# A change to a kernel

A Trainium2 kernel in Tile for eight cores. Each change is traced through the code before it is run; then its result is given, and at the end why.

## The inputs

From the reference program:

~~~python
D_MODEL = 1024
BATCH = 1
SEQ = 256
DEPTH = 2
N_MIXERS = 2
N_CONV_LAYERS = (DEPTH + 1) // 2
N_DELTA_LAYERS = DEPTH // 2
RMS_EPS = 1e-6
LN_EPS = 1e-5
CONV_WIDTH = 31
N_HEADS = 8
HEAD_DIM = D_MODEL // N_HEADS
KEY_DIM = N_HEADS * HEAD_DIM
VAL_DIM = N_HEADS * HEAD_DIM
QKV_DIM = 2 * KEY_DIM + VAL_DIM
N_DIRS = 2
IN_PROJ_DIM = QKV_DIM + VAL_DIM + 2 * N_DIRS * N_HEADS
SHORT_CONV = 5
CHUNK = 64
D_FF = ((8 * D_MODEL // 3 + 127) // 128) * 128
N_EXPERTS = 8
TOP_K = 2
D_FF_EXPERT = 7 * D_MODEL // 2
kernel_name = "hybrid_conformer_gdn_moe_encoder"
~~~

The reference program's inputs, by name, type and shape, before any split over the cores:

~~~text
x: bfloat16 [1, 256, 1024]
mix_norm: bfloat16 [2, 1024]
ffn_norm: bfloat16 [2, 1024]
cf_pw1_w: bfloat16 [1, 1024, 2048]
cf_pw1_b: bfloat16 [1, 2048]
cf_dw_w: bfloat16 [1, 31, 1024]
cf_dw_b: bfloat16 [1, 1024]
cf_ln_g: bfloat16 [1, 1024]
cf_ln_b: bfloat16 [1, 1024]
cf_pw2_w: bfloat16 [1, 1024, 1024]
cf_pw2_b: bfloat16 [1, 1024]
ffn_w_gate: bfloat16 [1, 1024, 2816]
ffn_w_up: bfloat16 [1, 1024, 2816]
ffn_w_down: bfloat16 [1, 2816, 1024]
gdn_w_in: bfloat16 [1, 1024, 4128]
gdn_conv_w: bfloat16 [1, 5, 3072]
gdn_a_log: bfloat16 [1, 2, 8]
gdn_dt_bias: bfloat16 [1, 2, 8]
gdn_o_norm: bfloat16 [1, 128]
gdn_w_out: bfloat16 [1, 1024, 1024]
moe_router: bfloat16 [1, 1024, 8]
moe_w_gate: bfloat16 [1, 8, 1024, 3584]
moe_w_up: bfloat16 [1, 8, 1024, 3584]
moe_w_down: bfloat16 [1, 8, 3584, 1024]
final_norm: bfloat16 [1024]
~~~

## The kernel

This version passes the check below.

~~~python
import numpy as np
from concourse import mybir
import concourse.bass as bass
BF = mybir.dt.bfloat16
F32 = mybir.dt.float32
FR = mybir.dt.float32r
HF = mybir.dt.float16
AF = mybir.ActivationFunctionType
OP = mybir.AluOpType
AX = mybir.AxisListType
ALL8 = ("core_a", "core_b", "hbm")
G = [list(range(8))]
P = 128
def input_shard_spec():
    return {
        "x": (None, ALL8, None),
        "cf_dw_w": (None, None, ALL8),
        "cf_dw_b": (None, ALL8),
        "ffn_w_gate": (None, None, ALL8),
        "ffn_w_up": (None, None, ALL8),
        "ffn_w_down": (None, ALL8, None),
        "gdn_a_log": (None, None, ALL8),
        "gdn_dt_bias": (None, None, ALL8),
        "moe_w_gate": (None, "hbm", None, ("core_a", "core_b")),
        "moe_w_up": (None, "hbm", None, ("core_a", "core_b")),
        "moe_w_down": (None, "hbm", ("core_a", "core_b"), None),
    }
F32C = ("ident", "uf", "ub")
def _consts():
    p = np.arange(P)[:, None]
    f = np.arange(P)[None, :]
    mats = {
        "ident": (p == f),
        "ones": np.ones((P, P)),
        "uf": (p <= f),
        "ub": (p >= f),
        "nsf": -1.0 * (f < p),
        "nsb": -1.0 * (f > p),
        "b16": (p // 16 == f // 16),
        "o32": (p // 32 == f // 32) & (p // 16 != f // 16),
        "o64": (p // 64 == f // 64) & (p // 32 != f // 32),
        "o128": (p // 64 != f // 64),
    }
    names = list(mats)
    arr = [np.concatenate([np.asarray(mats[n], np.float32) for n in names if (n in F32C) == w], axis=1) for w in (True, False)]
    sel = np.zeros((8, 2, 4, P), np.float32)
    for g in range(2):
        for i in range(4):
            sel[g * 4 + i, g, i, :] = 1.0
    import ml_dtypes
    arr[1] = arr[1].astype(ml_dtypes.bfloat16)
    return names, arr, sel.reshape(8, 2 * 4 * P)
def kernel(tc, ins, outs):
    nc = tc.nc
    V, S, T, GP, SY = nc.vector, nc.scalar, nc.tensor, nc.gpsimd, nc.sync
    pid = nc.partition_id()
    out = outs[0]
    names, carr, sarr = _consts()
    cdram = [nc.inline_tensor(carr[0], "kconstsf"), nc.inline_tensor(carr[1], "kconstsb")]
    sdram = nc.inline_tensor(sarr, "ksel")
    from contextlib import ExitStack
    es = ExitStack()
    with es:
        cp = es.enter_context(tc.sbuf_pool(name="cp", bufs=1))
        wl = es.enter_context(tc.sbuf_pool(name="wl", bufs=1))
        ac = es.enter_context(tc.sbuf_pool(name="ac", bufs=1))
        pp = es.enter_context(tc.psum_pool(name="pp", bufs=8))
        mid_cm = tc.sbuf_pool(name="mid", bufs=1, side=None)
        mid = mid_cm.__enter__()
        early = tc.sbuf_pool(name="early", bufs=1)
        ew = early.__enter__()
        def bank(name, dt=F32):
            return pp.tile([P, 512 if dt == F32 else 1024], dt, name=name, tag="b")
        def allgather(dst, src):
            with tc.collective(replica_groups=G, shared_outs=[dst], sems=1) as cc:
                (r,) = cc.sems
                cc.remote_dma_broadcast_einops(dst, src, remote_sem=r, repeat="R p f -> S p R f")
                cc.wait_inc(r, 16, acquire=[dst])
        def alltoall(dst, src):
            with tc.collective(replica_groups=G, shared_outs=[dst], sems=1) as cc:
                (r,) = cc.sems
                cc.remote_dma_broadcast_einops(dst, src, remote_sem=r, rearrange="R p S f -> S p R f")
                cc.wait_inc(r, 16, acquire=[dst])
        C = {}
        for w in range(2):
            nn = [n for n in names if (n in F32C) == (w == 0)]
            cst = cp.tile([P, len(nn) * P], F32 if w == 0 else BF, name="cst%d" % w)
            GP.dma_start(out=cst[:], in_=cdram[w][:, :])
            for i, n in enumerate(nn):
                C[n] = cst[:, i * P:(i + 1) * P]
        xs = cp.tile([32, 1024], BF, name="xs")
        S.dma_start(out=xs[:], in_=ins["x"][0])
        rows = cp.tile([P, P], BF, name="rows")
        V.memset(rows[:], 0.0)
        def k8(ap):
            return ap.rearrange("l (k p) -> (l k) p", p=P)
        S.dma_start(out=rows[0:16, :], in_=k8(ins["mix_norm"][:, :]))
        S.dma_start(out=rows[16:32, :], in_=k8(ins["ffn_norm"][:, :]))
        GP.dma_start(out=rows[32:40, :], in_=k8(ins["cf_ln_g"][:, :]))
        GP.dma_start(out=rows[40:48, :], in_=k8(ins["cf_ln_b"][:, :]))
        GP.dma_start(out=rows[48:56, :], in_=k8(ins["cf_pw2_b"][:, :]))
        GP.dma_start(out=rows[56:64, :], in_=ins["final_norm"][:].rearrange("(k p) -> k p", p=P))
        S.dma_start(out=rows[64:65, :], in_=ins["cf_dw_b"][:, :])
        pb = ins["cf_pw1_b"][:, :]
        S.dma_start(out=rows[65:66, :], in_=pb[:, bass.ds(pid * P, P)])
        S.dma_start(out=rows[66:67, :], in_=pb[:, bass.ds(pid * P + 1024, P)])
        S.dma_start(out=rows[82:113, :], in_=ins["cf_dw_w"][0])
        for j in range(3):
            S.dma_start(out=rows[67 + 5 * j:72 + 5 * j, :],
                        in_=ins["gdn_conv_w"][0][:, bass.ds(pid * P + j * 1024, P)])
        pw1 = ew.tile([P, 8, 256], BF, name="pw1")
        pw1v = ins["cf_pw1_w"][0].rearrange("(k p) n -> p k n", p=P)
        SY.dma_start(out=pw1[:, :, 0:P], in_=pw1v[:, :, bass.ds(pid * P, P)])
        SY.dma_start(out=pw1[:, :, P:256], in_=pw1v[:, :, bass.ds(pid * P + 1024, P)])
        pw2 = ew.tile([P, 8, 1024], BF, name="pw2")
        pw2v = ins["cf_pw2_w"][0].rearrange("(k p) n -> p k n", p=P)
        for k in range(0, 8, 2):
            SY.dma_start(out=pw2[:, k:k + 2, :], in_=pw2v[:, k:k + 2, :])
        fg = ew.tile([P, 8, 352], BF, name="fg")
        fu = ew.tile([P, 8, 352], BF, name="fu")
        for (t, n) in ((fg, "ffn_w_gate"), (fu, "ffn_w_up")):
            v = ins[n][0].rearrange("(k p) n -> p k n", p=P)
            for k in range(0, 8, 4):
                SY.dma_start(out=t[:, k:k + 4, :], in_=v[:, k:k + 4, :])
        fd = ew.tile([P, 3, 1024], BF, name="fd")
        FK = (128, 128, 96)
        for k in range(3):
            SY.dma_start(out=fd[:FK[k], k, :], in_=ins["ffn_w_down"][0, k * P:k * P + FK[k], :])
        win = mid.tile([P, 8, 4, P], BF, name="win")
        winv = ins["gdn_w_in"][0].rearrange("(k p) n -> p k n", p=P)
        for j in range(4):
            SY.dma_start(out=win[:, :, j, :], in_=winv[:, :, bass.ds(pid * P + j * 1024, P)])
        wg = mid.tile([P, 8, 32], BF, name="wg")
        SY.dma_start(out=wg[:], in_=winv[:, :, 4096:4128])
        S.dma_start(out=rows[113:114, :], in_=ins["gdn_o_norm"][:, :])
        al = cp.tile([P, 2], BF, name="al")
        SY.dma_start(out=al[:], in_=ins["gdn_a_log"][0].rearrange("d h -> (d h)").partition_broadcast(P))
        dtb = cp.tile([P, 2], BF, name="dtb")
        SY.dma_start(out=dtb[:], in_=ins["gdn_dt_bias"][0].rearrange("d h -> (d h)").partition_broadcast(P))
        rt = cp.tile([P, 8, 8], BF, name="rt")
        SY.dma_start(out=rt[:], in_=ins["moe_router"][0].rearrange("(k p) e -> p k e", p=P))
        wout = mid.tile([P, 8, 1024], BF, name="wout")
        woutv = ins["gdn_w_out"][0].rearrange("(k p) n -> p k n", p=P)
        for k in range(0, 8, 2):
            SY.dma_start(out=wout[:, k:k + 2, :], in_=woutv[:, k:k + 2, :])
        MW = {}
        def load_moe(pool, e, which):
            if which == "d":
                t = pool.tile([P, 7, 1024], BF, name="md%d" % e)
                v = ins["moe_w_down"][0, e].rearrange("(k p) n -> p k n", p=P)
                for k in range(7):
                    SY.dma_start(out=t[:, k, :], in_=v[:, k, :])
            else:
                t = pool.tile([P, 8, 896], BF, name="m%s%d" % (which, e))
                v = ins["moe_w_gate" if which == "g" else "moe_w_up"][0, e].rearrange("(k p) n -> p k n", p=P)
                for k in range(0, 8, 2):
                    SY.dma_start(out=t[:, k:k + 2, :], in_=v[:, k:k + 2, :])
            MW[(e, which)] = t
        for e, w in ((0, "g"), (0, "u"), (0, "d"), (1, "g"), (1, "u"), (1, "d"), (2, "g")):
            load_moe(wl, e, w)
        identb = cp.tile([P, P], BF, name="identb")
        V.tensor_copy(identb[:], C["ident"])
        identh = cp.tile([P, P], HF, name="identh")
        V.tensor_copy(identh[:], C["ident"])
        ident256 = cp.tile([P, P], BF, name="ident256")
        V.tensor_scalar(out=ident256[:], in0=C["ident"], scalar1=256.0, scalar2=None, op0=OP.mult)
        onesb = cp.tile([P, P], BF, name="onesb")
        V.tensor_copy(onesb[:], C["ones"])
        identr = cp.tile([P, P], FR, name="identr")
        V.tensor_copy(identr[:], C["ident"])
        colp = bank("colp", BF)
        T.transpose(colp[:, 0:P], rows[:], identb[:])
        cols = cp.tile([P, P], F32, name="cols")
        V.tensor_copy(cols[:], colp[:, 0:P])
        nrm = cp.tile([P, 40], F32, name="nrm")
        V.tensor_scalar(out=nrm[:, 0:32], in0=cols[:, 0:32], scalar1=32.0, scalar2=None, op0=OP.mult)
        V.tensor_scalar(out=nrm[:, 32:40], in0=cols[:, 56:64], scalar1=32.0, scalar2=None, op0=OP.mult)
        diag = ew.tile([P, 31, P], BF, name="diag")
        for k in range(31):
            eng = V
            eng.tensor_scalar(out=diag[:, k, :], in0=identb[:], scalar1=cols[:, 82 + k:83 + k], scalar2=None, op0=OP.mult)
        diag2 = mid.tile([P, 15, P], BF, name="diag2")
        for k in range(15):
            eng = V
            eng.tensor_scalar(out=diag2[:, k, :], in0=identb[:], scalar1=cols[:, 67 + k:68 + k], scalar2=None, op0=OP.mult)
        xtp = bank("xtp", BF)
        for k in range(8):
            T.transpose(xtp[:, k * 32:(k + 1) * 32], xs[:, k * P:(k + 1) * P], identb[0:32, 0:32])
        x0 = ac.tile([P, 8, 32], F32, name="x0")
        V.tensor_copy(x0[:].rearrange("p a b -> p (a b)"), xtp[:, 0:256])
        epsb = cp.tile([P, 4], F32, name="epsb")
        for i, v in enumerate((1024.0 * 1e-6, 1e-5, 1e-6, 1.0)):
            V.memset(epsb[:, i:i + 1], v)
        def V_r(o, i, ei):
            S.activation(out=o, in_=i, func=AF.Ln, bias=epsb[:, ei:ei + 1])
            S.activation(out=o, in_=o, func=AF.Exp, scale=-0.5)
        def rms_stats(xt, tag):
            sq = ac.tile([P, 8, 32], BF, name="sq" + tag, tag="sq")
            S.activation(out=sq[:], in_=xt[:], func=AF.Square)
            ps = bank("st" + tag)
            for k in range(8):
                T.matmul(ps[:, 0:32], lhsT=onesb[:], rhs=sq[:, k, :], start=(k == 0), stop=(k == 7))
            r = ac.tile([P, 32], F32, name="r" + tag, tag="r")
            V_r(r[:], ps[:, 0:32], 0)
            return r
        def rmsnorm(xt, g0, tag, dt=HF):
            xg = ac.tile([P, 8, 32], F32, name="xg" + tag, tag="xg")
            V.tensor_tensor(out=xg[:], in0=xt[:], in1=nrm[:, g0:g0 + 8].unsqueeze(2).to_broadcast([P, 8, 32]), op=OP.mult)
            r = rms_stats(xt, tag)
            h = ac.tile([P, 8, 32], dt, name="h" + tag, tag="h")
            V.tensor_tensor(out=h[:], in0=xg[:], in1=r[:].unsqueeze(1).to_broadcast([P, 8, 32]), op=OP.mult)
            return h
        def gather_h(h, tag):
            ha = ac.tile([P, 8, 256], HF, name="ha" + tag, tag="ha", bufs=2)
            allgather(ha[:], h[:].rearrange("p a b -> p (a b)"))
            return ha[:].rearrange("p r (k t) -> p r k t", k=8)
        def hk(ha, k, t0=0, t1=8):
            return ha[:, t0:t1, k, :]
        h0 = rmsnorm(x0, 0, "0")
        ha = gather_h(h0, "0")
        pa, pbk = bank("pa"), bank("pbk")
        for k in range(8):
            T.matmul(pa[:, 0:256], lhsT=pw1[:, k, 0:P], rhs=hk(ha, k), start=(k == 0), stop=(k == 7))
        for k in range(8):
            T.matmul(pbk[:, 0:256], lhsT=pw1[:, k, P:256], rhs=hk(ha, k), start=(k == 0), stop=(k == 7))
        hb = ew.tile([P, 1], F32, name="hb")
        V.tensor_scalar(out=hb[:], in0=cols[:, 66:67], scalar1=0.5, scalar2=None, op0=OP.mult)
        sg = ew.tile([P, 256], F32, name="sg", tag="sg")
        S.activation(out=sg[:], in_=pbk[:, 0:256], func=AF.Tanh, bias=hb[:], scale=0.5)
        V.tensor_scalar(out=sg[:], in0=sg[:], scalar1=0.5 * 2.0 ** -6, scalar2=0.5 * 2.0 ** -6, op0=OP.mult, op1=OP.add)
        up = ew.tile([P, 256 + 30], HF, name="up")
        V.memset(up[:], 0.0)
        V.scalar_tensor_tensor(out=up[:, 15:271], in0=pa[:, 0:256], scalar=cols[:, 65:66], in1=sg[:], op0=OP.add, op1=OP.mult)
        pc = bank("pc")
        for k in range(31):
            T.matmul(pc[:, 0:256], lhsT=diag[:, k, :], rhs=up[:, k:k + 256], start=(k == 0), stop=(k == 30))
        cv = ew.tile([P, 8, 32], F32, name="cv", tag="cv")
        V.tensor_scalar(out=cv[:].rearrange("p a b -> p (a b)"), in0=pc[:, 0:256], scalar1=2.0 ** 6, scalar2=cols[:, 64:65], op0=OP.mult, op1=OP.add)
        cr = ew.tile([P, 8, 64], BF, name="cr")
        crx = ew.tile([P, 8, 32], F32, name="crx")
        alltoall(crx[:], cv[:])
        V.tensor_copy(cr[:, :, 0:32], crx[:])
        S.activation(out=cr[:, :, 32:64], in_=crx[:], func=AF.Square)
        pst = bank("pst")
        for k in range(8):
            T.matmul(pst[:, 0:64], lhsT=onesb[:], rhs=cr[:, k, :], start=(k == 0), stop=(k == 7))
        mom = ew.tile([P, 64], F32, name="mom")
        V.tensor_scalar(out=mom[:], in0=pst[:, 0:64], scalar1=1.0 / 1024, scalar2=None, op0=OP.mult)
        var = ew.tile([P, 32], F32, name="var")
        V.tensor_tensor(out=var[:], in0=mom[:, 0:32], in1=mom[:, 0:32], op=OP.mult)
        V.tensor_tensor(out=var[:], in0=mom[:, 32:64], in1=var[:], op=OP.subtract)
        rstd = ew.tile([P, 32], F32, name="rstd")
        V.tensor_scalar(out=var[:], in0=var[:], scalar1=0.0, scalar2=None, op0=OP.max)
        V_r(rstd[:], var[:], 1)
        ln = ew.tile([P, 8, 32], F32, name="ln", tag="sg")
        def b8(ap):
            return ap.unsqueeze(1).to_broadcast([P, 8, 32])
        def bt(ap):
            return ap.unsqueeze(2).to_broadcast([P, 8, 32])
        V.tensor_tensor(out=ln[:], in0=crx[:], in1=b8(mom[:, 0:32]), op=OP.subtract)
        V.tensor_tensor(out=ln[:], in0=ln[:], in1=b8(rstd[:]), op=OP.mult)
        V.tensor_tensor(out=ln[:], in0=ln[:], in1=bt(cols[:, 32:40]), op=OP.mult)
        V.tensor_tensor(out=ln[:], in0=ln[:], in1=bt(cols[:, 40:48]), op=OP.add)
        S.activation(out=ln[:], in_=ln[:], func=AF.Silu)
        sv = ew.tile([P, 8, 64], BF, name="sv")
        V.tensor_copy(sv[:, :, 0:32], ln[:])
        V.tensor_tensor(out=sv[:, :, 32:64], in0=ln[:], in1=sv[:, :, 0:32], op=OP.subtract)
        xb0 = ew.tile([P, 8, 32], F32, name="xb0", tag="cv")
        V.tensor_tensor(out=xb0[:], in0=x0[:], in1=bt(cols[:, 48:56]), op=OP.add)
        def sq_matmul(w, rhs_of_k, name, base, xn):
            ps = bank(name)
            for m in range(8):
                for k in range(8):
                    T.matmul(ps[:, m * 64:(m + 1) * 64], lhsT=w[:, k, m * P:(m + 1) * P], rhs=rhs_of_k(k), start=(k == 0), stop=(k == 7))
            v = ps[:].rearrange("p (m a t) -> p m a t", m=8, a=2)
            V.tensor_tensor(out=xn[:], in0=v[:, :, 0, :], in1=base[:], op=OP.add)
            V.tensor_tensor(out=xn[:], in0=v[:, :, 1, :], in1=xn[:], op=OP.add)
        x1 = ac.tile([P, 8, 32], F32, name="x1")
        sq_matmul(pw2, lambda k: sv[:, k, :], "pw2o", xb0, x1)
        h1 = rmsnorm(x1, 16, "1")
        ha = gather_h(h1, "1")
        hf = ew.tile([P, 3, 256], HF, name="hf")
        for m in range(3):
            M = FK[m]
            pg, pu = bank("pg%d" % m), bank("pu%d" % m)
            for k in range(8):
                T.matmul(pg[:M, 0:256], lhsT=fg[:, k, m * P:m * P + M], rhs=hk(ha, k), start=(k == 0), stop=(k == 7))
            for k in range(8):
                T.matmul(pu[:M, 0:256], lhsT=fu[:, k, m * P:m * P + M], rhs=hk(ha, k), start=(k == 0), stop=(k == 7))
            sl = ew.tile([P, 256], F32, name="sl%d" % m, tag="sl", bufs=2)
            S.activation(out=sl[:M], in_=pg[:M, 0:256], func=AF.Silu)
            V.scalar_tensor_tensor(out=hf[:M, m, :], in0=sl[:M], scalar=2.0 ** -6, in1=pu[:M, 0:256], op0=OP.mult, op1=OP.mult)
        def reduce_partials(banks_of, xprev, tag, pre):
            snd = ac.tile([P, 8, 8, 32], HF, name="snd" + tag, tag="ha", bufs=2)
            for d2 in range(4):
                ps = banks_of(d2)
                for j in range(2):
                    d = d2 * 2 + j
                    src = ps[:, j * 256:(j + 1) * 256].rearrange("p (s t) -> p s t", s=8)
                    if j:
                        V.tensor_scalar(out=snd[:, :, d, :], in0=src, scalar1=pre, scalar2=None, op0=OP.mult)
                    else:
                        S.activation(out=snd[:, :, d, :], in_=src, func=AF.Copy, scale=pre)
            rcv = ac.tile([P, 8, 256], HF, name="rcv" + tag, tag="ha", bufs=2)
            alltoall(rcv[:], snd[:].rearrange("p s a b -> p s (a b)"))
            ps = bank("sum" + tag)
            for r in range(8):
                T.matmul(ps[:, 0:256], lhsT=ident256[:], rhs=rcv[:, r, :], start=(r == 0), stop=(r == 7))
            xn = ac.tile([P, 8, 32], F32, name="xn" + tag, tag="xn", bufs=2)
            V.tensor_tensor(out=xn[:], in0=ps[:, 0:256].rearrange("p (a b) -> p a b", a=8), in1=xprev[:], op=OP.add)
            return xn
        def ffn_down(d2):
            ps = bank("fdn%d" % d2)
            for j in range(2):
                d = d2 * 2 + j
                for k in range(3):
                    T.matmul(ps[:, j * 256:(j + 1) * 256], lhsT=fd[:FK[k], k, d * P:(d + 1) * P], rhs=hf[:FK[k], k, :], start=(k == 0), stop=(k == 2))
            return ps
        x2 = reduce_partials(ffn_down, x1, "f", 2.0 ** -2)
        early.__exit__(None, None, None)
        gdn_cm = tc.sbuf_pool(name="gdn", bufs=1)
        gd = gdn_cm.__enter__()
        h2 = rmsnorm(x2, 8, "2")
        ha = gather_h(h2, "2")
        ch = []
        for j in range(3):
            ps = bank("pj%d" % j)
            for k in range(8):
                T.matmul(ps[:, 0:256], lhsT=win[:, k, j, :], rhs=hk(ha, k), start=(k == 0), stop=(k == 7))
            pd = gd.tile([P, 260], HF, name="pd%d" % j)
            V.memset(pd[:], 0.0)
            V.tensor_scalar(out=pd[:, 2:258], in0=ps[:, 0:256], scalar1=2.0 ** -6, scalar2=None, op0=OP.mult)
            cps = bank("cps%d" % j)
            for k in range(5):
                T.matmul(cps[:, 0:256], lhsT=diag2[:, 5 * j + k, :], rhs=pd[:, k:k + 256], start=(k == 0), stop=(k == 4))
            c = gd.tile([P, 256], F32 if j < 2 else HF, name="cc%d" % j)
            S.activation(out=c[:], in_=cps[:, 0:256], func=AF.Silu, scale=64.0)
            ch.append(c)
        qk = []
        for j in range(2):
            sq = gd.tile([P, 256], BF, name="qsq%d" % j, tag="qsq")
            V.tensor_tensor(out=sq[:], in0=ch[j][:], in1=ch[j][:], op=OP.mult)
            ps = bank("qss%d" % j)
            T.matmul(ps[:, 0:256], lhsT=onesb[:], rhs=sq[:], start=True, stop=True)
            r = gd.tile([P, 256], F32, name="qr%d" % j, tag="qr")
            V_r(r[:], ps[:, 0:256], 2)
            n = gd.tile([P, 256], HF, name="qn%d" % j)
            if j == 0:
                V.scalar_tensor_tensor(out=n[:], in0=ch[j][:], scalar=float(P) ** -0.5, in1=r[:], op0=OP.mult, op1=OP.mult)
            else:
                V.tensor_tensor(out=n[:], in0=ch[j][:], in1=r[:], op=OP.mult)
            qk.append(n)
        qT, kT = qk
        vT = ch[2]
        wsel = gd.tile([P, 8, 4], BF, name="wsel")
        V.tensor_copy(wsel[:], wg[:, :, bass.ds(pid, 4, step=8)])
        zT = gd.tile([P, 256], F32, name="zT")
        zps = bank("zps")
        for k in range(8):
            T.matmul(zps[:, 0:256], lhsT=win[:, k, 3, :], rhs=hk(ha, k), start=(k == 0), stop=(k == 7))
        S.activation(out=zT[:], in_=zps[:, 0:256], func=AF.Silu)
        gps4 = bank("gps4")
        for k in range(8):
            T.matmul(gps4[:4, 0:256], lhsT=wsel[:, k, :], rhs=hk(ha, k), start=(k == 0), stop=(k == 7))
        g4 = gd.tile([4, 256], F32, name="g4")
        V.tensor_copy(g4[:], gps4[:4, 0:256])
        gtps = bank("gtps")
        for c in range(2):
            T.transpose(gtps[:, c * 4:(c + 1) * 4], g4[:, c * P:(c + 1) * P], C["ident"][0:4, 0:4])
        gt = gd.tile([P, 2, 4], F32, name="gt")
        V.tensor_copy(gt[:].rearrange("p a b -> p (a b)"), gtps[:, 0:8])
        beta = gd.tile([P, 2, 2], F32, name="beta")
        S.activation(out=beta[:], in_=gt[:, :, 0:2], func=AF.Sigmoid)
        ya = gd.tile([P, 2, 2], F32, name="ya")
        V.tensor_tensor(out=ya[:], in0=gt[:, :, 2:4], in1=dtb[:].unsqueeze(1).to_broadcast([P, 2, 2]), op=OP.add)
        yn = gd.tile([P, 2, 2], F32, name="yn")
        V.scalar_tensor_tensor(out=yn[:], in0=ya[:], scalar=-1.0, in1=ya[:], op0=OP.mult, op1=OP.min)
        ye = gd.tile([P, 2, 2], F32, name="ye")
        S.activation(out=ye[:], in_=yn[:], func=AF.Exp)
        ea = gd.tile([P, 2], F32, name="ea")
        S.activation(out=ea[:], in_=al[:], func=AF.Exp)
        yl = gd.tile([P, 2, 2], F32, name="yl")
        S.activation(out=yl[:], in_=ye[:], func=AF.Ln, bias=1.0)
        V.scalar_tensor_tensor(out=ya[:], in0=ya[:], scalar=0.0, in1=yl[:], op0=OP.max, op1=OP.add)
        la = gd.tile([P, 2, 2], F32, name="la")
        V.scalar_tensor_tensor(out=la[:], in0=ya[:], scalar=-1.0, in1=ea[:].unsqueeze(1).to_broadcast([P, 2, 2]), op0=OP.mult, op1=OP.mult)
        gps = bank("gps")
        for d in range(2):
            T.matmul(gps[:, 2 * d:2 * d + 2], lhsT=C["uf"] if d == 0 else C["ub"], rhs=la[:, :, d], start=True, stop=True)
        gc = gd.tile([P, 4], F32, name="gc")
        V.tensor_copy(gc[:], gps[:, 0:4])
        grow = bank("grow")
        for d in range(2):
            for c in range(2):
                lb = gd.tile([P, P], F32, name="lb%d%d" % (d, c), tag="lb")
                V.tensor_copy(lb[:], la[:, c, d:d + 1].to_broadcast([P, P]))
                s = d * 2 + c
                T.matmul(grow[:, s * P:(s + 1) * P], lhsT=lb[:], rhs=C["uf"] if d == 0 else C["ub"], start=True, stop=True)
        gr4 = grow[:].rearrange("p (s f) -> p s f", s=4)
        gcb = gc[:].unsqueeze(2).to_broadcast([P, 4, P])
        yy = gd.tile([P, 4, P], F32, name="yy", tag="n", bufs=8)
        V.tensor_tensor(out=yy[:], in0=gr4, in1=gcb, op=OP.subtract)
        e1 = gd.tile([P, 4, P], F32, name="e1", tag="n", bufs=8)
        V.tensor_scalar(out=e1[:], in0=yy[:], scalar1=0.0, scalar2=None, op0=OP.max)
        S.activation(out=e1[:], in_=e1[:], func=AF.Exp, scale=-1.0)
        e2 = gd.tile([P, 4, P], F32, name="e2", tag="n", bufs=8)
        V.tensor_scalar(out=e2[:], in0=yy[:], scalar1=0.0, scalar2=None, op0=OP.min)
        S.activation(out=e2[:], in_=e2[:], func=AF.Exp)
        egr = gd.tile([P, 2, P], F32, name="egr", tag="eg")
        S.activation(out=egr[:, 0, :], in_=grow[:, P:2 * P], func=AF.Exp)
        S.activation(out=egr[:, 1, :], in_=grow[:, 2 * P:3 * P], func=AF.Exp)
        ec = gd.tile([P, 4], F32, name="ec")
        S.activation(out=ec[:], in_=gc[:], func=AF.Exp)
        glc = gd.tile([P, 2], F32, name="glc")
        V.tensor_tensor(out=glc[:, 0:1], in0=grow[:, P - 1:P], in1=gc[:, 0:1], op=OP.subtract)
        V.tensor_tensor(out=glc[:, 1:2], in0=grow[:, 3 * P:3 * P + 1], in1=gc[:, 3:4], op=OP.subtract)
        S.activation(out=glc[:], in_=glc[:], func=AF.Exp)
        tp = bank("tp", HF)
        for c in range(2):
            T.transpose(tp[:, c * P:(c + 1) * P], kT[:, c * P:(c + 1) * P], identh[:])
            T.transpose(tp[:, (2 + c) * P:(3 + c) * P], vT[:, c * P:(c + 1) * P], identh[:])
        kv = gd.tile([P, 4, P], F32, name="kv", tag="n", bufs=8)
        V.tensor_copy(kv[:].rearrange("p a b -> p (a b)"), tp[:, 0:512])
        rhs = gd.tile([P, 4, 2, P], FR, name="rhs", tag="rx", bufs=3)
        be = gd.tile([P, 4], F32, name="be")
        for d in range(2):
            for c in range(2):
                s = d * 2 + c
                V.tensor_tensor(out=be[:, s:s + 1], in0=beta[:, c, d:d + 1], in1=ec[:, s:s + 1], op=OP.mult)
                V.tensor_scalar(out=rhs[:, s, 0, :], in0=kv[:, 2 + c, :], scalar1=beta[:, c, d:d + 1], scalar2=None, op0=OP.mult)
                V.tensor_scalar(out=rhs[:, s, 1, :], in0=kv[:, c, :], scalar1=be[:, s:s + 1], scalar2=None, op0=OP.mult)
        kd = gd.tile([P, 2, P], FR, name="kd", tag="kd")
        V.tensor_scalar(out=kd[:, 0, :], in0=kv[:, 0, :], scalar1=glc[:, 0:1], scalar2=None, op0=OP.mult)
        V.tensor_scalar(out=kd[:, 1, :], in0=kv[:, 1, :], scalar1=glc[:, 1:2], scalar2=None, op0=OP.mult)
        qd = gd.tile([P, 2, P], FR, name="qd", tag="qd")
        V.tensor_tensor(out=qd[:, 0, :], in0=qT[:, P:2 * P], in1=egr[:, 0, :], op=OP.mult)
        V.tensor_tensor(out=qd[:, 1, :], in0=qT[:, 0:P], in1=egr[:, 1, :], op=OP.mult)
        gm = bank("gm")
        for c in range(2):
            kc = kT[:, c * P:(c + 1) * P]
            T.matmul(gm[:, c * P:(c + 1) * P], lhsT=kc, rhs=kc, start=True, stop=True)
            T.matmul(gm[:, (2 + c) * P:(3 + c) * P], lhsT=kc, rhs=qT[:, c * P:(c + 1) * P], start=True, stop=True)
        m0 = gd.tile([P, 4, P], F32, name="m0", tag="n", bufs=8)
        pt = gd.tile([P, 4, P], FR, name="pt")
        ptm = gd.tile([P, 4, P], F32, name="ptm", tag="n", bufs=8)
        for d in range(2):
            ds_ = slice(2 * d, 2 * d + 2)
            gk = gm[:, 0:256].rearrange("p (c f) -> p c f", c=2)
            gq = gm[:, 256:512].rearrange("p (c f) -> p c f", c=2)
            ms = C["nsf" if d == 0 else "nsb"].unsqueeze(1).to_broadcast([P, 2, P])
            mu = C["uf" if d == 0 else "ub"].unsqueeze(1).to_broadcast([P, 2, P])
            V.tensor_tensor(out=m0[:, ds_, :], in0=gk, in1=ms, op=OP.mult)
            V.tensor_tensor(out=ptm[:, ds_, :], in0=gq, in1=mu, op=OP.mult)
        V.tensor_tensor(out=pt[:], in0=ptm[:], in1=e2[:], op=OP.mult)
        M = gd.tile([P, 4, P], FR, name="M", tag="n", bufs=8)
        for d in range(2):
            for c in range(2):
                s = d * 2 + c
                V.scalar_tensor_tensor(out=M[:, s, :], in0=e1[:, s, :], scalar=beta[:, c, d:d + 1], in1=m0[:, s, :], op0=OP.mult, op1=OP.mult)
        mtp = bank("mtp")
        for s in range(4):
            T.matmul(mtp[:, s * P:(s + 1) * P], lhsT=M[:, s, :], rhs=identr[:], start=True, stop=True)
        MT = MT2 = gd.tile([P, 4, P], FR, name="MT")
        V.tensor_copy(MT[:].rearrange("p a b -> p (a b)"), mtp[:])
        def masked(src, m, name, eng):
            t = gd.tile([P, 4, P], FR, name=name, tag="n" if name in ("D", "DT") else "o", bufs=8 if name in ("D", "DT") else 4)
            eng.tensor_tensor(out=t[:], in0=src[:].bitcast(F32), in1=C[m].unsqueeze(1).to_broadcast([P, 4, P]), op=OP.mult)
            return t
        D, DT = masked(M, "b16", "D", V), masked(MT, "b16", "DT", V)
        O32, O32T = masked(M, "o32", "O32", V), masked(MT, "o32", "O32T", V)
        O64, O64T = masked(M, "o64", "O64", V), masked(MT, "o64", "O64T", V)
        idb4 = C["ident"].unsqueeze(1).to_broadcast([P, 4, P])
        Tm = gd.tile([P, 4, P], FR, name="Tm0", tag="n", bufs=8)
        TT = gd.tile([P, 4, P], FR, name="TT0", tag="n", bufs=8)
        V.tensor_tensor(out=Tm[:], in0=D[:].bitcast(F32), in1=idb4, op=OP.add)
        V.tensor_tensor(out=TT[:], in0=DT[:].bitcast(F32), in1=idb4, op=OP.add)
        def mm4(name, pairs, out_eng):
            ps = bank("p" + name)
            for s in range(4):
                lst = pairs(s)
                for i, (a, b) in enumerate(lst):
                    T.matmul(ps[:, s * P:(s + 1) * P], lhsT=a, rhs=b, start=(i == 0), stop=(i == len(lst) - 1))
            t = gd.tile([P, 4, P], FR, name=name, tag="n", bufs=8)
            if out_eng is V:
                V.tensor_copy(t[:].rearrange("p a b -> p (a b)"), ps[:])
            else:
                S.copy(t[:].rearrange("p a b -> p (a b)"), ps[:])
            return t
        for it in range(3):
            D2 = mm4("D%d" % it, lambda s: [(DT[:, s, :], D[:, s, :])], V)
            D2T = mm4("DT%d" % it, lambda s: [(D[:, s, :], DT[:, s, :])], S)
            Tn = mm4("T%d" % it, lambda s: [(identr[:], Tm[:, s, :]), (D2T[:, s, :], Tm[:, s, :])], V)
            TTn = mm4("TT%d" % it, lambda s: [(identr[:], TT[:, s, :]), (D2[:, s, :], TT[:, s, :])], S)
            D, DT, Tm, TT = D2, D2T, Tn, TTn
        for (it, O, OT) in ((32, O32, O32T), (64, O64, O64T)):
            W = mm4("W%d" % it, lambda s: [(OT[:, s, :], Tm[:, s, :])], V)
            U = mm4("U%d" % it, lambda s: [(O[:, s, :], TT[:, s, :])], S)
            Tn = mm4("T%d" % it, lambda s: [(identr[:], Tm[:, s, :]), (TT[:, s, :], W[:, s, :])], V)
            TTn = mm4("TT%d" % it, lambda s: [(identr[:], TT[:, s, :]), (Tm[:, s, :], U[:, s, :])], S)
            Tm, TT = Tn, TTn
        OXT = masked(MT2, "o128", "OXT", V)
        def mm4w(name, pairs):
            t = gd.tile([P, 4, 256], FR, name=name, tag="rx", bufs=3)
            for d in range(2):
                ps = bank("p%s%d" % (name, d))
                for c in range(2):
                    s = d * 2 + c
                    lst = pairs(s)
                    for i, (a, b) in enumerate(lst):
                        T.matmul(ps[:, c * 256:(c + 1) * 256], lhsT=a, rhs=b, start=(i == 0), stop=(i == len(lst) - 1))
                src = ps[:].rearrange("p (c f) -> p c f", c=2)
                if d == 0:
                    V.tensor_copy(t[:, 0:2, :], src)
                else:
                    S.copy(t[:, 2:4, :], src)
            return t
        R2 = rhs[:].rearrange("p s a f -> p s (a f)")
        X1 = mm4w("X1", lambda s: [(TT[:, s, :], R2[:, s, :])])
        Y1 = mm4w("Y1", lambda s: [(OXT[:, s, :], X1[:, s, :])])
        X = mm4w("X", lambda s: [(identr[:], X1[:, s, :]), (TT[:, s, :], Y1[:, s, :])])
        first, second = (0, 3), (1, 2)
        sps = bank("sps")
        ktp = bank("ktp")
        for d in range(2):
            T.matmul(sps[:, d * P:(d + 1) * P], lhsT=kd[:, d, :], rhs=X[:, first[d], 0:P], start=True, stop=True)
            T.matmul(ktp[:, d * P:(d + 1) * P], lhsT=X[:, second[d], P:256], rhs=identr[:], start=True, stop=True)
        st = ac.tile([P, 2, P], FR, name="st", tag="xg")
        V.tensor_copy(st[:].rearrange("p a b -> p (a b)"), sps[:, 0:256])
        kcT = gd.tile([P, 2, P], FR, name="kcT", tag="eg")
        S.copy(kcT[:].rearrange("p a b -> p (a b)"), ktp[:, 0:256])
        ups = bank("ups")
        for d in range(2):
            T.matmul(ups[:, d * P:(d + 1) * P], lhsT=kcT[:, d, :], rhs=st[:, d, :], start=True, stop=True)
        un = gd.tile([P, 2, P], FR, name="un", tag="kd")
        for d in range(2):
            V.tensor_tensor(out=un[:, d, :], in0=X[:, second[d], 0:P].bitcast(F32), in1=ups[:, d * P:(d + 1) * P], op=OP.subtract)
        ob = gd.tile([P, 2, P], HF, name="ob")
        for c in range(2):
            po = bank("po%d" % c)
            if c == 0:
                lst = [(pt[:, 0, :], X[:, 0, 0:P]), (qd[:, 1, :], st[:, 1, :]), (pt[:, 2, :], un[:, 1, :])]
            else:
                lst = [(pt[:, 3, :], X[:, 3, 0:P]), (qd[:, 0, :], st[:, 0, :]), (pt[:, 1, :], un[:, 0, :])]
            for i, (a, b) in enumerate(lst):
                T.matmul(po[:, 0:P], lhsT=a, rhs=b, start=(i == 0), stop=(i == 2))
            junk = gd.tile([P, P], F32, name="junk%d" % c, tag="junk")
            ssq = gd.tile([P, 1], F32, name="ssq%d" % c)
            S.activation(out=junk[:], in_=po[:, 0:P], func=AF.Square, accum_out=ssq[:])
            S.activation(out=ssq[:], in_=ssq[:], func=AF.Ln, scale=1.0 / P, bias=epsb[:, 2:3])
            S.activation(out=ssq[:], in_=ssq[:], func=AF.Exp, scale=-0.5)
            V.tensor_scalar(out=ob[:, c, :], in0=po[:, 0:P], scalar1=ssq[:], scalar2=None, op0=OP.mult)
        otp = bank("otp", HF)
        for c in range(2):
            T.transpose(otp[:, c * P:(c + 1) * P], ob[:, c, :], identh[:])
        of32 = gd.tile([P, 8, 32], F32, name="of32", tag="eg")
        V.scalar_tensor_tensor(out=of32[:].rearrange("p a b -> p (a b)"), in0=otp[:, 0:256], scalar=cols[:, 113:114], in1=zT[:], op0=OP.mult, op1=OP.mult)
        os_ = gd.tile([P, 8, 64], BF, name="os_", tag="kd")
        V.tensor_copy(os_[:, :, 0:32], of32[:])
        V.tensor_tensor(out=os_[:, :, 32:64], in0=of32[:], in1=os_[:, :, 0:32], op=OP.subtract)
        orx = gd.tile([P, 8, 64], BF, name="orx", tag="qd")
        alltoall(orx[:], os_[:])
        x3 = ac.tile([P, 8, 32], F32, name="x3")
        sq_matmul(wout, lambda k: orx[:, k, :], "wo", x2, x3)
        gdn_cm.__exit__(None, None, None)
        mid_cm.__exit__(None, None, None)
        late = es.enter_context(tc.sbuf_pool(name="late", bufs=1))
        for e, w in ((2, "u"), (2, "d"), (3, "g"), (3, "u"), (3, "d")):
            load_moe(late, e, w)
        selp = late.tile([8, 4 * P], F32, name="selp")
        GP.dma_start(out=selp[:], in_=sdram[:, bass.ds((pid % 2) * 4 * P, 4 * P)])
        h3 = rmsnorm(x3, 24, "3", dt=F32)
        h3b = ac.tile([P, 8, 32], HF, name="h3b")
        V.tensor_copy(h3b[:], h3[:])
        ha = gather_h(h3b, "3")
        rtf = late.tile([P, 8, 8], F32, name="rtf")
        V.tensor_copy(rtf[:], rt[:])
        lps = bank("lps")
        for k in range(8):
            T.matmul(lps[:32, 0:8], lhsT=h3[:, k, :], rhs=rtf[:, k, :], start=(k == 0), stop=(k == 7))
        lg = ac.tile([32, 8], F32, name="lg")
        V.tensor_copy(lg[:], lps[:32, 0:8])
        mx = ac.tile([32, 8], F32, name="mx")
        V.max(out=mx[:], in_=lg[:])
        nv1 = ac.tile([32, 1], F32, name="nv1")
        V.tensor_scalar(out=nv1[:], in0=mx[:, 0:1], scalar1=-1.0, scalar2=None, op0=OP.mult)
        eg = ac.tile([32, 8], F32, name="eg")
        S.activation(out=eg[:], in_=lg[:], func=AF.Exp, bias=nv1[:])
        den = ac.tile([32, 1], F32, name="den")
        S.activation(out=den[:], in_=mx[:, 1:2], func=AF.Exp, bias=nv1[:])
        V.tensor_scalar(out=den[:], in0=den[:], scalar1=1.0, scalar2=None, op0=OP.add)
        V.reciprocal(den[:], den[:])
        V.tensor_scalar(out=eg[:], in0=eg[:], scalar1=den[:], scalar2=None, op0=OP.mult)
        gate = ac.tile([32, 8], F32, name="gate")
        V.scalar_tensor_tensor(out=gate[:], in0=lg[:], scalar=mx[:, 1:2], in1=eg[:], op0=OP.is_ge, op1=OP.mult)
        gtp = bank("gtp")
        T.transpose(gtp[:8, 0:32], gate[:], C["ident"][0:32, 0:32])
        gts = ac.tile([8, 32], F32, name="gts")
        V.tensor_copy(gts[:], gtp[:8, 0:32])
        gT = late.tile([8, 8, 32], F32, name="gT")
        allgather(gT[:], gts[:])
        moeps = [pp.tile([P, 512], F32, name="mo%d" % i, tag="b") for i in range(4)]
        for e in range(4):
            gb = bank("gb%d" % e)
            T.matmul(gb[:, 0:256], lhsT=selp[:, e * P:(e + 1) * P], rhs=gT[:].rearrange("p a b -> p (a b)"), start=True, stop=True)
            gbs = late.tile([P, 256], F32, name="gbs%d" % e, tag="gbs")
            V.tensor_copy(gbs[:], gb[:, 0:256])
            g, u, dn = MW[(e, 'g')], MW[(e, 'u')], MW[(e, 'd')]
            hm = late.tile([P, 7, 256], HF, name="hm%d" % e, tag="hm")
            for m in range(7):
                pg = bank("mpg%d%d" % (e, m))
                for j, w in enumerate((g, u)):
                    for k in range(8):
                        T.matmul(pg[:, j * 256:(j + 1) * 256], lhsT=w[:, k, m * P:(m + 1) * P], rhs=hk(ha, k), start=(k == 0), stop=(k == 7))
                sl = late.tile([P, 256], F32, name="msl%d%d" % (e, m), tag="msl")
                S.activation(out=sl[:], in_=pg[:, 0:256], func=AF.Silu)
                V.tensor_tensor(out=sl[:], in0=sl[:], in1=pg[:, 256:512], op=OP.mult)
                V.scalar_tensor_tensor(out=hm[:, m, :], in0=sl[:], scalar=2.0 ** -6, in1=gbs[:], op0=OP.mult, op1=OP.mult)
            for d in range(8):
                for m in range(7):
                    T.matmul(moeps[d // 2][:, (d % 2) * 256:(d % 2 + 1) * 256], lhsT=dn[:, m, d * P:(d + 1) * P], rhs=hm[:, m, :],
                             start=(e == 0 and m == 0 and d % 2 == 0), stop=(e == 3 and m == 6), skip_group_check=True)
        x4 = reduce_partials(lambda d2: moeps[d2], x3, "m", 2.0 ** -2)
        hfin = rmsnorm(x4, 32, "4", dt=BF)
        op = bank("op", BF)
        for k in range(8):
            T.transpose(op[:32, k * P:(k + 1) * P], hfin[:, k, :], identb[:])
        of = ac.tile([32, 1024], BF, name="of")
        V.tensor_copy(of[:], op[:32, :])
        oa = late.tile([32, 8, 1024], BF, name="oa", tag="mu2")
        allgather(oa[:], of[:])
        SY.dma_start(out=out[0].rearrange("(r t) d -> t r d", r=8), in_=oa[:])
~~~

## The check

Each version is built for the chip and then run in the instruction-level simulator with its race detector on. The run must end, and the outputs must be finite and agree with the reference within bounds. A version can fail by a data race, a semaphore race, a deadlock, NaN or inf, wrong values, a read of memory that it has not written, or a refusal by the build. The simulator fills memory that was never written with NaN and refuses most reads of bytes that still belong to an earlier tile. Tile gives a tile its slot at its first write; tiles of one tag take their slots in the order in which the code first writes them, while other ready work may be reordered; a deadlock over slots is found when the kernel is built.

## Change 1, to the kernel above

~~~diff
--- before.py
+++ after.py
@@ -43,21 +43,23 @@
     }
     names = list(mats)
     arr = [np.concatenate([np.asarray(mats[n], np.float32) for n in names if (n in F32C) == w], axis=1) for w in (True, False)]
-    sel = np.zeros((8, 2, 4, P), np.float32)
+    sel = np.zeros((8, 2, 4, P), np.float16)
     for g in range(2):
         for i in range(4):
             sel[g * 4 + i, g, i, :] = 1.0
     import ml_dtypes
     arr[1] = arr[1].astype(ml_dtypes.bfloat16)
-    return names, arr, sel.reshape(8, 2 * 4 * P)
+    iota = np.concatenate([np.broadcast_to(np.arange(256.0), (P, 256)), np.arange(P)[:, None] + np.array([[0.0, 128.0]])], axis=1).astype(np.float16)
+    return names, arr, sel.reshape(8, 2 * 4 * P), iota
 def kernel(tc, ins, outs):
     nc = tc.nc
     V, S, T, GP, SY = nc.vector, nc.scalar, nc.tensor, nc.gpsimd, nc.sync
     pid = nc.partition_id()
     out = outs[0]
-    names, carr, sarr = _consts()
+    names, carr, sarr, iarr = _consts()
     cdram = [nc.inline_tensor(carr[0], "kconstsf"), nc.inline_tensor(carr[1], "kconstsb")]
     sdram = nc.inline_tensor(sarr, "ksel")
+    idram = nc.inline_tensor(iarr, "kiota")
     from contextlib import ExitStack
     es = ExitStack()
     with es:
@@ -144,20 +146,26 @@
         for k in range(0, 8, 2):
             SY.dma_start(out=wout[:, k:k + 2, :], in_=woutv[:, k:k + 2, :])
         MW = {}
-        def load_moe(pool, e, which):
+        def load_moe(pool, e, which, tag=None, into=None):
             if which == "d":
-                t = pool.tile([P, 7, 1024], BF, name="md%d" % e)
+                t = into or pool.tile([P, 7, 1024], BF, name="md%d" % e, tag=tag or "md%d" % e)
                 v = ins["moe_w_down"][0, e].rearrange("(k p) n -> p k n", p=P)
                 for k in range(7):
                     SY.dma_start(out=t[:, k, :], in_=v[:, k, :])
             else:
-                t = pool.tile([P, 8, 896], BF, name="m%s%d" % (which, e))
+                t = into or pool.tile([P, 8, 896], BF, name="m%s%d" % (which, e), tag=tag or "m%s%d" % (which, e))
                 v = ins["moe_w_gate" if which == "g" else "moe_w_up"][0, e].rearrange("(k p) n -> p k n", p=P)
                 for k in range(0, 8, 2):
                     SY.dma_start(out=t[:, k:k + 2, :], in_=v[:, k:k + 2, :])
             MW[(e, which)] = t
         for e, w in ((0, "g"), (0, "u"), (0, "d"), (1, "g"), (1, "u"), (1, "d"), (2, "g")):
             load_moe(wl, e, w)
+        selp = cp.tile([8, 4, P], HF, name="selp")
+        GP.dma_start(out=selp[:].rearrange("p a b -> p (a b)"), in_=sdram[:, bass.ds((pid % 2) * 4 * P, 4 * P)])
+        iotah = cp.tile([P, 258], HF, name="iotah")
+        GP.dma_start(out=iotah[:], in_=idram[:, :])
+        pidx = cp.tile([P, 2], F32, name="pidx")
+        V.tensor_copy(pidx[:], iotah[:, 256:258])
         identb = cp.tile([P, P], BF, name="identb")
         V.tensor_copy(identb[:], C["ident"])
         identh = cp.tile([P, P], HF, name="identh")
@@ -287,7 +295,7 @@
                 T.matmul(pg[:M, 0:256], lhsT=fg[:, k, m * P:m * P + M], rhs=hk(ha, k), start=(k == 0), stop=(k == 7))
             for k in range(8):
                 T.matmul(pu[:M, 0:256], lhsT=fu[:, k, m * P:m * P + M], rhs=hk(ha, k), start=(k == 0), stop=(k == 7))
-            sl = ew.tile([P, 256], F32, name="sl%d" % m, tag="sl", bufs=2)
+            sl = ew.tile([P, 256], F32, name="sl%d" % m, tag="sl")
             S.activation(out=sl[:M], in_=pg[:M, 0:256], func=AF.Silu)
             V.scalar_tensor_tensor(out=hf[:M, m, :], in0=sl[:M], scalar=2.0 ** -6, in1=pu[:M, 0:256], op0=OP.mult, op1=OP.mult)
         def reduce_partials(banks_of, xprev, tag, pre):
@@ -564,10 +572,8 @@
         gdn_cm.__exit__(None, None, None)
         mid_cm.__exit__(None, None, None)
         late = es.enter_context(tc.sbuf_pool(name="late", bufs=1))
-        for e, w in ((2, "u"), (2, "d"), (3, "g"), (3, "u"), (3, "d")):
+        for e, w in ((2, "u"), (2, "d")):
             load_moe(late, e, w)
-        selp = late.tile([8, 4 * P], F32, name="selp")
-        GP.dma_start(out=selp[:], in_=sdram[:, bass.ds((pid % 2) * 4 * P, 4 * P)])
         h3 = rmsnorm(x3, 24, "3", dt=F32)
         h3b = ac.tile([P, 8, 32], HF, name="h3b")
         V.tensor_copy(h3b[:], h3[:])
@@ -598,28 +604,116 @@
         V.tensor_copy(gts[:], gtp[:8, 0:32])
         gT = late.tile([8, 8, 32], F32, name="gT")
         allgather(gT[:], gts[:])
+        hT = late.tile([P, 2, 1024], HF, name="hT")
+        for c in range(2):
+            tps = bank("tps%d" % c, HF)
+            for k in range(8):
+                for r in range(4):
+                    T.transpose(tps[r * 32:(r + 1) * 32, k * P:(k + 1) * P], ha[:, c * 4 + r, k, :], identh[:], tile_position=(0, r * 32))
+            V.tensor_copy(hT[:, c, 0:512], tps[:, 0:512])
+            S.copy(hT[:, c, 512:1024], tps[:, 512:1024])
+        gTf = gT[:].rearrange("p a b -> p (a b)")
+        msk = late.tile([8, 256], F32, name="msk")
+        V.tensor_scalar(out=msk[:], in0=gTf, scalar1=0.0, scalar2=None, op0=OP.is_gt)
+        cum = late.tile([8, 256], F32, name="cum")
+        V.tensor_tensor_scan(out=cum[:], data0=msk[:], data1=msk[:], initial=0.0, op0=OP.add, op1=OP.bypass)
+        pos = late.tile([8, 256], F32, name="pos")
+        V.tensor_tensor(out=pos[:], in0=cum[:], in1=msk[:], op=OP.mult)
+        posh = late.tile([8, 256], HF, name="posh")
+        V.tensor_scalar(out=posh[:], in0=pos[:], scalar1=-1.0, scalar2=None, op0=OP.add)
+        gTh = late.tile([8, 256], HF, name="gTh")
+        S.copy(gTh[:], gTf)
+        cumh = late.tile([8, 1], HF, name="cumh")
+        V.tensor_copy(cumh[:], cum[:, 255:256])
+        sel4 = selp[:, :, 0]
+        pcp = bank("pcp")
+        for c in range(2):
+            T.matmul(pcp[:, c * 4:(c + 1) * 4], lhsT=posh[:, c * P:(c + 1) * P], rhs=sel4, start=True, stop=True)
+        T.matmul(pcp[0:1, 8:12], lhsT=cumh[:], rhs=sel4, start=True, stop=True)
+        posc = late.tile([P, 8], F32, name="posc")
+        V.tensor_copy(posc[:], pcp[:, 0:8])
+        cmx = late.tile([1, 1], F32, name="cmx")
+        V.tensor_reduce(out=cmx[:], in_=pcp[0:1, 8:12], op=OP.max, axis=AX.X)
+        cmi = late.tile([1, 1], mybir.dt.int32, name="cmi")
+        V.tensor_copy(cmi[:], cmx[:])
+        over = nc.values_load(cmi[0:1, 0:1], min_val=0, max_val=256)
+        def scatter_mat(e, o):
+            ps = bank("bc%d%d" % (e, o))
+            T.matmul(ps[:, 0:256], lhsT=selp[:, e, :], rhs=posh[:], start=True, stop=True)
+            T.matmul(ps[:, 256:512], lhsT=selp[:, e, :], rhs=gTh[:], start=True, stop=True)
+            gbs = late.tile([P, 256], F32, name="gbs%d%d" % (e, o), tag="gbs", bufs=2)
+            S.copy(gbs[:], ps[:, 256:512])
+            m = late.tile([P, 256], HF, name="sc%d%d" % (e, o), tag="sc%d" % e)
+            V.scalar_tensor_tensor(out=m[:], in0=ps[:, 0:256], scalar=pidx[:, o:o + 1], in1=gbs[:], op0=OP.is_equal, op1=OP.mult)
+            return m
+        def gather_x(e, o):
+            sm = late.tile([P, 2, P], HF, name="sm%d%d" % (e, o), tag="sm", bufs=2)
+            for c in range(2):
+                V.tensor_scalar(out=sm[:, c, :], in0=iotah[:, o * P:(o + 1) * P], scalar1=posc[:, c * 4 + e:c * 4 + e + 1], scalar2=None, op0=OP.is_equal)
+            xw = late.tile([P, 8, P], HF, name="xw%d%d" % (e, o), tag="xw", bufs=2)
+            for hb_ in range(2):
+                ps = bank("gx%d%d%d" % (e, o, hb_))
+                for kk in range(4):
+                    k = hb_ * 4 + kk
+                    for c in range(2):
+                        T.matmul(ps[:, kk * P:(kk + 1) * P], lhsT=hT[:, c, k * P:(k + 1) * P], rhs=sm[:, c, :], start=(c == 0), stop=(c == 1))
+                dst = xw[:, hb_ * 4:hb_ * 4 + 4, :].rearrange("p a b -> p (a b)")
+                if hb_:
+                    S.copy(dst, ps[:])
+                else:
+                    V.tensor_copy(dst, ps[:])
+            return xw
+        def expert(e, o, xw):
+            g, u, dn = MW[(e, 'g')], MW[(e, 'u')], MW[(e, 'd')]
+            hm = late.tile([P, 7, P], HF, name="hm%d%d" % (e, o), tag="hm", bufs=2)
+            for m0_ in range(0, 7, 2):
+                nm = min(2, 7 - m0_)
+                pg = bank("mpg%d%d%d" % (e, o, m0_))
+                for j, w in enumerate((g, u)):
+                    for mm in range(nm):
+                        for k in range(8):
+                            T.matmul(pg[:, (2 * j + mm) * P:(2 * j + mm + 1) * P], lhsT=w[:, k, (m0_ + mm) * P:(m0_ + mm + 1) * P], rhs=xw[:, k, :], start=(k == 0), stop=(k == 7))
+                sl = late.tile([P, 256], F32, name="msl%d%d%d" % (e, o, m0_), tag="msl", bufs=2)
+                S.activation(out=sl[:, 0:nm * P], in_=pg[:, 0:nm * P], func=AF.Silu)
+                V.scalar_tensor_tensor(out=hm[:, m0_:m0_ + nm, :].rearrange("p a b -> p (a b)"), in0=sl[:, 0:nm * P], scalar=2.0 ** -6,
+                                       in1=pg[:, 256:256 + nm * P], op0=OP.mult, op1=OP.mult)
+            y = late.tile([P, 1024], HF, name="y%d%d" % (e, o), tag="y%d" % e)
+            for n in range(2):
+                ps = bank("yd%d%d%d" % (e, o, n))
+                for m in range(7):
+                    T.matmul(ps[:], lhsT=hm[:, m, :], rhs=dn[:, m, n * 512:(n + 1) * 512], start=(m == 0), stop=(m == 6))
+                if n:
+                    S.activation(out=y[:, 512:1024], in_=ps[:], func=AF.Copy, scale=0.25)
+                else:
+                    V.tensor_scalar(out=y[:, 0:512], in0=ps[:], scalar1=0.25, scalar2=None, op0=OP.mult)
+            return y
+        scm = [scatter_mat(e, 0) for e in range(4)]
+        xws = [gather_x(e, 0) for e in range(2)]
+        ys = []
+        for e in range(4):
+            ys.append(expert(e, 0, xws[e]))
+            if e == 0:
+                for w in "gud":
+                    load_moe(wl, 3, w, tag="m%s0" % w)
+            if e + 2 < 4:
+                xws.append(gather_x(e + 2, 0))
         moeps = [pp.tile([P, 512], F32, name="mo%d" % i, tag="b") for i in range(4)]
-        for e in range(4):
-            gb = bank("gb%d" % e)
-            T.matmul(gb[:, 0:256], lhsT=selp[:, e * P:(e + 1) * P], rhs=gT[:].rearrange("p a b -> p (a b)"), start=True, stop=True)
-            gbs = late.tile([P, 256], F32, name="gbs%d" % e, tag="gbs")
-            V.tensor_copy(gbs[:], gb[:, 0:256])
-            g, u, dn = MW[(e, 'g')], MW[(e, 'u')], MW[(e, 'd')]
-            hm = late.tile([P, 7, 256], HF, name="hm%d" % e, tag="hm")
-            for m in range(7):
-                pg = bank("mpg%d%d" % (e, m))
-                for j, w in enumerate((g, u)):
-                    for k in range(8):
-                        T.matmul(pg[:, j * 256:(j + 1) * 256], lhsT=w[:, k, m * P:(m + 1) * P], rhs=hk(ha, k), start=(k == 0), stop=(k == 7))
-                sl = late.tile([P, 256], F32, name="msl%d%d" % (e, m), tag="msl")
-                S.activation(out=sl[:], in_=pg[:, 0:256], func=AF.Silu)
-                V.tensor_tensor(out=sl[:], in0=sl[:], in1=pg[:, 256:512], op=OP.mult)
-                V.scalar_tensor_tensor(out=hm[:, m, :], in0=sl[:], scalar=2.0 ** -6, in1=gbs[:], op0=OP.mult, op1=OP.mult)
+        def combine(ys, scm, first):
             for d in range(8):
-                for m in range(7):
-                    T.matmul(moeps[d // 2][:, (d % 2) * 256:(d % 2 + 1) * 256], lhsT=dn[:, m, d * P:(d + 1) * P], rhs=hm[:, m, :],
-                             start=(e == 0 and m == 0 and d % 2 == 0), stop=(e == 3 and m == 6), skip_group_check=True)
-        x4 = reduce_partials(lambda d2: moeps[d2], x3, "m", 2.0 ** -2)
+                for e in range(4):
+                    T.matmul(moeps[d // 2][:, (d % 2) * 256:(d % 2 + 1) * 256], lhsT=ys[e][:, d * P:(d + 1) * P], rhs=scm[e][:],
+                             start=(first and e == 0 and d % 2 == 0), stop=(e == 3), skip_group_check=True)
+        combine(ys, scm, True)
+        with tc.If(over > P):
+            scm2 = [scatter_mat(e, 1) for e in range(4)]
+            ys2 = [None] * 4
+            for e in (3, 1, 2, 0):
+                if e == 0:
+                    for w in "gud":
+                        load_moe(wl, 0, w, into=MW[(3, w)])
+                ys2[e] = expert(e, 1, gather_x(e, 1))
+            combine(ys2, scm2, False)
+        x4 = reduce_partials(lambda d2: moeps[d2], x3, "m", 1.0)
         hfin = rmsnorm(x4, 32, "4", dt=BF)
         op = bank("op", BF)
         for k in range(8):
~~~

### Trace

1. Hunks in order.
 - `_consts`: `sel` becomes fp16; `iota` [128, 258] fp16 is added and inlined as `kiota`.
 - `load_moe`: gains `tag` and `into`.
 - `cp`: new tiles `selp` [8,4,128] HF, `iotah` [128,258] HF and `pidx` [128,2] F32.
 - `sl` in `ew`: loses `bufs=2`.
 - Late loads: expert 3 and the old F32 `selp` are dropped from `late`.
 - MoE: token-major `hT`, a scan for positions, register `over`, gather and scatter matrices, 128-slot experts. Expert 3 loads into the tags of expert 0, and `tc.If(over > P)` wraps a second pass. The `pre` factor of the last reduction becomes 1.0.

2. Space in the early phase, in bytes, with per-partition sizes padded to 32.
 - `cp` was 8064: constants 1536+1792, `xs` 2048, `rows` 256, `al`/`dtb` 64, `rt` 128, four identity-like tiles 1024, `identr` 512, `cols` 512, `nrm` 160, `epsb` 32. It gains 1024+544+32, giving 9664.
 - `wl`: 7 × 14336 = 100352.
 - `ac`: `x0` 1024, sq 512, r 128, xg 1024, h 1024, ha 8192, `x1` 1024, xn 2048, `x3` 1024, `h3b` 512, six small tiles 192, `gts` 128, `of` 2048 = 18880.
 - `mid`: 8192+512+16384+3840 = 28928.
 - `early`: weights 4096+16384+5632+5632+6144, `diag` 7936, the rest 8800 with one `sl` = 54624.
 The sum is 212448. The Trainium skill's SBUF page gives about 208 KiB usable, so about 400 bytes remain. With two `sl` buffers it would be 213472, over the limit; the cut was needed and suffices.

3. Space in the `gdn` phase, which also carries the larger `cp`.
 - `pd` 1632, `cc` 2560, qsq 512, qr 1024, qn 1024, wsel 64, zT 1024, g4 1024, eight small tiles 256, gc 32, lb 512.
 - n 16384, eg 1024, ec/glc 64, rx 12288, be 32, kd and qd 2048, pt and MT 4096, o 8192, ob 512, junk 512, ssq 64.
 These make 54880. The sum 9664+100352+18880+28928+54880 = 212704 leaves about 130 bytes. It fits, narrowly. `late` replaces `mid` and `gdn` (83808): `mu2` 16384, `md2` 14336, y 8192, `hT` 4096, xw 4096, hm 3584 and small tiles stay far below.

4. `sl` with one buffer: the ACT write for m=1 waits for the `scalar_tensor_tensor` of m=0. That instruction needs only `pu0` and `sl0`, both already issued. No cycle.

5. `hT`. For c=1, r=3, `ha[:, 7, k, :]` is [128,32], so the output is [32,128] at partitions 96:128, with `tile_position=(0, 96)`. Does the tile position match? Contraction starts at row 0 and the output at 96, so it does. Eight k blocks × 128 fp16 columns are 2048 bytes, one bank. Does a later transpose damage an earlier one? The PSUM page says the clearing touches bits, not data, and runs are even and aligned. All four column tiles share one row tile, so the row-tile collision does not arise. `V.tensor_copy` and `S.copy` read halves of one bank; the tracker serializes a same-bank pair within a tensor. Partition r*32+t of chunk c is token c*128+r*32+t, the flat order of `gTf`.

6. Positions. `msk` is 1 where the gate is above 0. The scan with `op0=OP.add, op1=OP.bypass` gives running counts. Example mask 1,0,1: `cum` 1,1,2; `pos` 1,0,2; `posh` 0,-1,1. Values -1..255 are exact in fp16, and a count of 256 is too. `posc` columns c*4+e come from K=8 matmuls against `selp[:, :, 0]`, one-hot rows g*4+i for g = pid%2. The [1,4] output at 8:12 has `start=True`; it clears bits of the bank in quadrant 0, but columns 0:8 are finished and not accumulated again. `tensor_reduce` reads the four counts, written by the third matmul.

7. Does `over` come from written data, and is a divergent branch harmful? `cmi` is converted from `cmx` before `values_load`. The If body holds local compute and local DMAs only; `reduce_partials` and `allgather` lie after it. Cores taking different branches skip no collective.

8. `gather_x(e,0)`: `sm[token, s]` is 1 where `posc == s`. `xw[feature, s]` sums c=0 and c=1, both groups closed in order per 128 columns. Each start clears bits only, and the previous column group is complete. An empty slot gives 0, and 0 through silu times 0 stays 0: no NaN.

9. `expert`, middle and last trips. At `m0_=2`, `nm=2`, gate columns are 0:256 and up 256:512. At `m0_=6`, `nm=1`, writes are at 0:128 and 256:384, and reads are exactly `pg[:, 0:128]` and `pg[:, 256:384]`. `hm[:, 6:7, :]` is written, so all 7 are. Down: lhsT [ff, slots], rhs `dn[:, m, 512n:...]` gives [slots, 512] fp32, one bank.

10. `scatter_mat`: in0 is PSUM and in1 is SBUF `gbs`, so one PSUM tensor input, as the PSUM page requires. The result is `gate` where position equals p + 128·o. Unselected tokens hold -1 and match nothing. Scales: 2^-6 × 0.25 = 2^-8, times `pre` 1.0, times `ident256` 256 = 1. The old path used 2^-6 × 2^-2. They agree.

11. Weights. After `expert(0,...)`, `load_moe(wl, 3, w, tag="m%s0" % w)` takes the slots of `mg0`, `mu0`, `md0`, whose last readers are already issued. Expert 3 reads `MW[(3, w)]` only at e=3. `xws` holds indices 0 and 1, then gains 2 after e=0 and 3 after e=1: each index exists in time, and two `xw` buffers free in that order.

12. If body: order 3, 1, 2, 0. Does the reload clobber expert 3? It happens at e=0, after `expert(3,1)`, into the same tile objects, so the tile history orders the writes behind those reads. `expert(0,1)` then reads `MW[(0, w)]`, set to that tile. `y` and `sc` tags have one buffer; their first-pass tiles are last read by `combine(ys, scm, True)`, before the If. `oa` on tag `mu2` comes after all uses of expert 2.

13. PSUM accumulation. In bank 0, d=0,e=0 starts; d=0,e=1..3 add; d=1,e=0 has no start and finds its bits cleared by the d=0 start, so it overwrites. The second `combine` never starts and adds. `moeps` holds four of eight slots through the If. Each of the other banks is released after its copy. No slot cycle.

14. Precision: h is fp16 as before and gathered exactly; gate and y are rounded to fp16, about 2^-11 relative. `hm` without the gate is larger by at most the inverse gate, still scaled by 2^-6. Neither suggests a wrong value or an overflow.

15. Weighing. No certain fault remains. The tightest margin is space, about 130 bytes in the `gdn` phase, closed by 212704 against about 208 KiB. The riskiest new access is the expert 0 reload `into=MW[(3, w)]` inside the If, closed by the order `(3, 1, 2, 0)`. Residual doubt lies with the builder's acceptance of `tile_position` on a transpose, the scan with bypass, and DMAs within the If. The forecast is a pass.

Verdict before the run: it passes the check (chance of passing: 77 in 100).

### Result

The version passed the check.

## Why change 1 passed

A near version deadlocked:

~~~text
concourse.bass_interp.DeadlockException: Deadlock detected!
Tile mg0_2717 (needed by I-2718, InstDMACopy from kernel.py::159) is waiting for a slot of tag 'mg0' (without tag= or offset=, a tile's tag is its name) of pool 'wl' (bufs=1); all of that tag's slots are held by mg3_1626.
Tile mu0_2722 (needed by I-2723, InstDMACopy from kernel.py::159) is waiting for a slot of tag 'mu0' (without tag= or offset=, a tile's tag is its name) of pool 'wl' (bufs=1); all of that tag's slots are held by mu3_1631.
[cut]
~~~

From that version to this one:

~~~diff
--- before.py
+++ after.py
@@ -147,12 +147,12 @@
             SY.dma_start(out=wout[:, k:k + 2, :], in_=woutv[:, k:k + 2, :])
         MW = {}
-        def load_moe(pool, e, which, tag=None):
+        def load_moe(pool, e, which, tag=None, into=None):
             if which == "d":
-                t = pool.tile([P, 7, 1024], BF, name="md%d" % e, tag=tag or "md%d" % e)
+                t = into or pool.tile([P, 7, 1024], BF, name="md%d" % e, tag=tag or "md%d" % e)
                 v = ins["moe_w_down"][0, e].rearrange("(k p) n -> p k n", p=P)
                 for k in range(7):
                     SY.dma_start(out=t[:, k, :], in_=v[:, k, :])
             else:
-                t = pool.tile([P, 8, 896], BF, name="m%s%d" % (which, e), tag=tag or "m%s%d" % (which, e))
+                t = into or pool.tile([P, 8, 896], BF, name="m%s%d" % (which, e), tag=tag or "m%s%d" % (which, e))
                 v = ins["moe_w_gate" if which == "g" else "moe_w_up"][0, e].rearrange("(k p) n -> p k n", p=P)
                 for k in range(0, 8, 2):
@@ -711,5 +711,5 @@
                 if e == 0:
                     for w in "gud":
-                        load_moe(wl, 0, w)
+                        load_moe(wl, 0, w, into=MW[(3, w)])
                 ys2[e] = expert(e, 1, gather_x(e, 1))
             combine(ys2, scm2, False)
~~~

The place most easily broken is the weight rotation in the tags `mg0`, `mu0` and `md0`, each with one slot in pool `wl`. After `expert(0, ...)`, `load_moe(wl, 3, w, tag="m%s0" % w)` takes those slots for expert 3. Inside `tc.If(over > P)` expert 0 is needed again.

The near version called `load_moe(wl, 0, w)` there, which made a new tile per tag. Its message says that `mg0_2717` waits for a slot of tag `mg0` while `mg3_1626` holds them all, and that `mu0_2722` likewise waits on `mu3_1631`. By source order the last reads of expert 3 come earlier in the same body, so the likely reason that the slot was not handed over is that it was not released inside the If. The message does not print that step.

The kept version passes `into=MW[(3, w)]`. `t = into or pool.tile(...)` then makes no tile, so no slot is asked for. The DMAs are further writes to the tile that expert 3 read, ordered behind those reads by its access history. The order `for e in (3, 1, 2, 0)` puts expert 3 first and the overwrite last, and `MW[(e, which)] = t` makes `expert(0, 1, ...)` read the reloaded bytes.

On a chip. No chip run of this version is shown, and a pass in the simulator leaves that open.

The trace in hindsight. The forecast was right. Step 12 decided it: `into=` reuses the same tile objects and the order `(3, 1, 2, 0)` keeps the overwrite behind expert 3's reads. It did not name the slot wait that a fresh tile would meet in the If.

The pass settles the doubts of step 15 for the build: `tile_position` on a transpose, the scan with bypass, and DMAs within the If.

To carry over. When a reload inside a `tc.If` body goes to a one-buffer tag whose slot a tile from before the If still holds, check whether it creates a new tile or writes into the held one, and that every read of the old contents precedes it.
